# A change to a kernel

A Trainium2 kernel in Tile for eight cores. Each change is traced through the code before it is run; then its result is given, and at the end why.

## The inputs

From the reference program:

~~~python
D_MODEL = 1024
BATCH = 1
SEQ = 512
DEPTH = 2
CHUNK = 64
N_MIXERS = 2
N_CONV_LAYERS = (DEPTH + 1) // 2
N_SSD_LAYERS = DEPTH // 2
N_MOD = 6
EPS = 1e-6
SC_WIDTH = 3
M_EXPAND = 2
M_D_INNER = M_EXPAND * D_MODEL
M_HEAD_DIM = 64
M_N_HEADS = M_D_INNER // M_HEAD_DIM
M_N_GROUPS = 8
M_HEADS_PER_GROUP = M_N_HEADS // M_N_GROUPS
M_D_STATE = 128
M_CONV_WIDTH = 4
M_CONV_DIM = M_D_INNER + 2 * M_N_GROUPS * M_D_STATE
M_IN_DIM = M_D_INNER + M_CONV_DIM + M_N_HEADS
SSD_CHUNK = CHUNK
D_FF = -(-8 * D_MODEL // (3 * 256)) * 256
kernel_name = "hybrid_shortconv_ssd_streaming_trunk"
_drawn_inputs = setup_float32
def setup_float32(seed: int = 0) -> dict:
    key = jax.random.key(0)
    ks = jax.random.split(key, 20)
    f32 = jnp.float32
    nrm = lambda k, shape, scale: jax.random.normal(k, shape, f32) * scale
    dt_init = jnp.exp(jax.random.uniform(ks[11], (N_SSD_LAYERS, M_N_HEADS), f32,
                                         np.log(1e-3), np.log(1e-1)))
    return {
        "x": nrm(ks[0], (BATCH, SEQ, D_MODEL), 1.0),
        "c": nrm(ks[1], (BATCH, D_MODEL), 1.0),
        "ada_w": nrm(ks[2], (D_MODEL, DEPTH * N_MOD * D_MODEL), 0.5 * D_MODEL ** -0.5),
        "ada_b": nrm(ks[3], (DEPTH * N_MOD * D_MODEL,), 0.02),
        "norm_g": 1.0 + nrm(ks[4], (DEPTH, 4, D_MODEL), 0.02),
        "a_w_in": nrm(ks[5], (N_CONV_LAYERS, D_MODEL, 3 * D_MODEL), D_MODEL ** -0.5),
        "a_conv_w": nrm(ks[6], (N_CONV_LAYERS, SC_WIDTH, D_MODEL), SC_WIDTH ** -0.5),
        "a_w_out": nrm(ks[7], (N_CONV_LAYERS, D_MODEL, D_MODEL), D_MODEL ** -0.5),
        "m_w_in": nrm(ks[8], (N_SSD_LAYERS, D_MODEL, M_IN_DIM), D_MODEL ** -0.5),
        "m_conv_w": nrm(ks[9], (N_SSD_LAYERS, M_CONV_WIDTH, M_CONV_DIM), M_CONV_WIDTH ** -0.5),
        "m_conv_b": nrm(ks[10], (N_SSD_LAYERS, M_CONV_DIM), 0.02),
        "m_dt_bias": dt_init + jnp.log(-jnp.expm1(-dt_init)),
        "m_a_log": jnp.log(jax.random.uniform(ks[12], (N_SSD_LAYERS, M_N_HEADS), f32, 1.0, 16.0)),
        "m_d": 1.0 + nrm(ks[13], (N_SSD_LAYERS, M_N_HEADS), 0.1),
        "m_norm_g": 1.0 + nrm(ks[14], (N_SSD_LAYERS, M_D_INNER), 0.02),
        "m_w_out": nrm(ks[15], (N_SSD_LAYERS, M_D_INNER, D_MODEL), M_D_INNER ** -0.5),
        "f_w_in": nrm(ks[16], (DEPTH, D_MODEL, 2 * D_FF), D_MODEL ** -0.5),
        "f_w_out": nrm(ks[17], (DEPTH, D_FF, D_MODEL), D_FF ** -0.5),
    }
def setup_float32(seed=0):
    import zlib
    import numpy as np
    out = dict(_drawn_inputs(seed))
    spreads = {}
    factors = {'norm_g': 2.715, 'm_conv_b': 8.0, 'm_d': 28.264, 'm_norm_g': 42.831}
    for name, (base, spread) in spreads.items():
        noise = np.random.default_rng([zlib.crc32(name.encode()), seed]).standard_normal(out[name].shape)
        drawn = base * np.exp(spread * noise) if base else spread * noise
        out[name] = __import__('jax').numpy.asarray(drawn.astype(out[name].dtype))
    for name, factor in factors.items():
        out[name] = (out[name] * factor).astype(out[name].dtype)
    return out
def setup_inputs():
    return {k: jnp.asarray(v).astype(jnp.bfloat16) for k, v in setup_float32(0).items()}
~~~

## The kernel

This version passes the check below. Parts that the changes do not touch are left out, as marked.

~~~python
from concourse import mybir, bass
F32 = mybir.dt.float32
BF = mybir.dt.bfloat16
I32 = mybir.dt.int32
ALU = mybir.AluOpType
ACTF = mybir.ActivationFunctionType
AX = mybir.AxisListType
G8 = [list(range(8))]
ET = mybir.EngineType
CORES = ("core_a", "core_b", "hbm")
P = 128
T = 512
NPC = 2
PT = T // NPC
ST = PT // 8
CH = 128
NCH = PT // CH
FF = 352
EPS = 1e-6
def input_shard_spec():
    return {
        "c": (None, CORES),
        "ada_w": (CORES, None),
        "a_conv_w": (None, None, CORES),
        "a_w_out": (None, CORES, None),
        "m_dt_bias": (None, CORES),
        "m_a_log": (None, CORES),
        "m_d": (None, CORES),
        "m_norm_g": (None, CORES),
        "m_w_out": (None, CORES, None),
        "f_w_out": (None, CORES, None),
    }
class Op:
    def __init__(self, eng, dur, fn, lat, banks, ready, idx):
        self.eng, self.dur, self.fn, self.lat, self.banks, self.ready, self.idx = eng, dur, fn, lat, banks, ready, idx
        self.preds, self.succs, self.tail, self.uses = {}, [], 0.0, []
class Bank:
    def __init__(self):
        self.left, self.end, self.id = 0, 0.0, None
class Plan:
    def __init__(self):
        self.ops, self.writer, self.readers = [], {}, {}
    def op(self, eng, dur, rd, wr, fn, lat=0.0, banks=(), ready=0.0):
        o = Op(eng, dur, fn, lat, banks, ready, len(self.ops))
        self.ops.append(o)
        def dep(p, raw):
            if p is o:
                return
            d = 0.16 if p.eng != eng else (0.13 if raw and eng != "PE" else 0.0)
            if raw:
                d += p.lat
            o.preds[p] = max(o.preds.get(p, 0.0), d)
        for k in rd:
            if k in self.writer:
                dep(self.writer[k], True)
        for k in wr:
            if k in self.writer:
                dep(self.writer[k], True)
            for r in self.readers.get(k, ()):
                dep(r, False)
        for k in rd:
            self.readers.setdefault(k, []).append(o)
        for k in wr:
            self.writer[k] = o
            self.readers[k] = []
        for k in set(list(rd) + list(wr)):
            if isinstance(k, Bank):
                o.uses.append(k)
                k.left += 1
        return o
    def run(self, start, nbanks, busy, window=0.25):
        for o in self.ops:
            for p in o.preds:
                p.succs.append(o)
        for o in reversed(self.ops):
            o.tail = o.dur + max([s.preds[o] + s.tail for s in o.succs], default=0.0)
        wait = {o: len(o.preds) for o in self.ops}
        ready = {o: max(o.ready, start) for o in self.ops}
        cand = [o for o in self.ops if not wait[o]]
        free = {"PE": start, "ACT": start, "DVE": start, "POOL": start, "SP": start}
        pool = [(busy.get(i, start), i) for i in range(nbanks)]
        placed = 0
        while cand:
            best = None
            starts = []
            for o in cand:
                s = max(ready[o], free[o.eng])
                if o.banks:
                    if len(pool) < len(o.banks):
                        continue
                    pool.sort()
                    s = max(s, pool[len(o.banks) - 1][0])
                starts.append((s, o))
            assert starts, "no PSUM bank"
            s0, o0 = min(starts, key=lambda x: (x[0], -x[1].tail))
            s, o = max(((s, o) for s, o in starts if o.eng == o0.eng and s <= s0 + window), key=lambda x: (x[1].tail, -x[0]))
            cand.remove(o)
            for b in o.banks:
                b.id = pool.pop(0)[1]
            end = s + o.dur
            free[o.eng] = end
            o.fn()
            placed += 1
            for b in o.uses:
                b.left -= 1
                b.end = max(b.end, end)
                if not b.left:
                    pool.append((b.end + 0.16, b.id))
            for n in o.succs:
                ready[n] = max(ready[n], end + n.preds[o])
                wait[n] -= 1
                if not wait[n]:
                    cand.append(n)
        assert placed == len(self.ops), "cycle"
def kernel(tc, ins, outs):
    from contextlib import ExitStack
    nc = tc.nc
    out = outs[0]
    V, A, PE, PL, SP = nc.vector, nc.scalar, nc.tensor, nc.gpsimd, nc.sync
    with ExitStack() as es:
        es.enter_context(nc.allow_low_precision("bf16 matmul operands"))
        es.enter_context(nc.allow_non_contiguous_dma("small vectors"))
        const = es.enter_context(tc.tile_pool(name="const", bufs=1))
        wp = es.enter_context(tc.tile_pool(name="w", bufs=1))
        big = es.enter_context(tc.tile_pool(name="big", bufs=1))
        wk = es.enter_context(tc.tile_pool(name="wk", bufs=1))
        psum = es.enter_context(tc.tile_pool(name="psum", bufs=1, space=bass.MemoryType.PSUM))
        pbank = [psum.tile([P, 512], F32, name=f"bank{i}") for i in range(8)]
        def bank(i, dt=F32):
            return pbank[i][:] if dt == F32 else pbank[i][:].bitcast(dt)
        cvec = const.tile([P, 1], BF, name="cvec")
        v1 = const.tile([96, P], BF, name="v1")
        v2 = const.tile([96, P], BF, name="v2")
        with tc.manual_schedule(engines={ET.Activation}):
            A.dma_start(out=cvec[:], in_=ins["c"][0, :].rearrange("(p o) -> p o", o=1))
            A.preload_act_table_set("natural_log_exp_and_others")
            A.dma_start(out=v1[:], in_=ins["ada_b"][:].rearrange("(j q) -> j q", q=P))
            A.dma_start(out=v2[0:64, :], in_=ins["norm_g"][:, :, :].rearrange("i n (f q) -> (i n f) q", q=P))
            A.dma_start(out=v2[64:67, :], in_=ins["a_conv_w"][0, :, :])
        pid = SP.partition_id()
        queue = []
        depth = [4]
        mixing = [False]
        def load(out, in_):
            i = SP.dma_start(out=out, in_=in_)
            if len(queue) >= depth[0]:
                tc.add_manual_dep(i.ins, queue[-depth[0]].ins.name,
                                  mybir.DependencyInfo(mybir.DependencyClass.Sync, mybir.DependencyReason.DATA),
                                  reason="short load queue")
            queue.append(i)
            if mixing[0]:
                issue_small()
        smalls = []
        def small(out, in_):
            smalls.append((out, in_))
        def issue_small():
            if smalls:
                o, i = smalls.pop(0)
                SP.dma_start(out=o, in_=i)
# ... lines 160 to 166 left out
        cb0 = const.tile([1, 4, P], BF, name="cb0")
        small(cb0[0:1, 0:2, :],
                     ins["m_conv_b"][0:1, bass.ds(pid * 256, 256)].rearrange("o (j q) -> o j q", q=P))
        for k in range(2):
            small(cb0[0:1, 2 + k, :], ins["m_conv_b"][0:1, bass.ds(pid * P + 2048 + 1024 * k, P)])
        dtb = const.tile([P, 4], BF, name="dtb")
        small(dtb[:], ins["m_dt_bias"][0:1, :].to_broadcast([P, 4]))
        alog = const.tile([P, 4], BF, name="alog")
        small(alog[:], ins["m_a_log"][0:1, :].to_broadcast([P, 4]))
        dsk = const.tile([P, 2], BF, name="dsk")
        dv = ins["m_d"][0, :].rearrange("(b h) -> h b", h=2)
        for h in range(2):
            small(dsk[64 * h:64 * h + 64, :], dv[h:h + 1, :].to_broadcast([64, 2]))
        ada = wp.tile([P, 96, P], BF, name="ada", tag="sh1")
        adav = ins["ada_w"][:, :].rearrange("p (j q) -> p j q", q=P)
        def load_ada(lo, hi):
            for j in range(lo, hi, 8):
                load(ada[:, j:j + 8, :], adav[:, j:j + 8, :])
        xboth = wp.tile([P, 8, 1024], BF, name="xboth", tag="sh0")
        xin = xboth[:, 0:4, :]
        xn = xboth[:, 4:8, :]
        xv = ins["x"][0, :, :].rearrange("(k p) d -> p k d", p=P)
        load(xin[:, 0, :], xv[:, 0, :])
        load_ada(0, 8)
        load(xin[:, 1, :], xv[:, 1, :])
        load_ada(8, 16)
        load(xin[:, 2, :], xv[:, 2, :])
        load(xin[:, 3, :], xv[:, 3, :])
        wa = wp.tile([P, 8, 3, P], BF, name="wa")
        for b in (1, 2, 0):
            for kh in range(2):
                load(wa[:, 4 * kh:4 * kh + 4, b, :],
                             ins["a_w_in"][0, 512 * kh:512 * kh + 512, bass.ds(pid * P + b * 1024, P)].rearrange("(k p) q -> p k q", p=P))
        load_ada(16, 48)
        wao = wp.tile([P, 8, P], BF, name="wao")
        load(wao[:], ins["a_w_out"][0, :, :].rearrange("p (f q) -> p f q", q=P))
        xo = const.tile([ST * NPC, 1024], BF, name="xo")
        for q in range(NPC):
            load(xo[q * ST:(q + 1) * ST, :], ins["x"][0, bass.ds(pid * ST + q * PT, ST), :])
        wfi, wfo = [], []
        def load_ffn(i):
            w = wp.tile([P, 8, 2, FF], BF, name=f"wfi{i}")
            for kh in range(2):
                for b in range(2):
                    load(w[:, 4 * kh:4 * kh + 4, b, :],
                                 ins["f_w_in"][i, 512 * kh:512 * kh + 512, bass.ds(pid * FF + b * 2816, FF)].rearrange("(k p) q -> p k q", p=P))
            wo = wp.tile([P, 3, 1024], BF, name=f"wfo{i}")
            for k in range(2):
                load(wo[:, k, :], ins["f_w_out"][i, k * P:(k + 1) * P, :])
            load(wo[0:96, 2, :], ins["f_w_out"][i, 256:352, :])
            wfi.append(w)
            wfo.append(wo)
        load_ffn(0)
        mixing[0] = True
        depth[0] = 2
        load_ada(48, 96)
        wm = wp.tile([P, 8, 772], BF, name="wm")
        def wmcol(lo, n, off):
            for kh in range(2):
                load(wm[:, 4 * kh:4 * kh + 4, lo:lo + n],
                             ins["m_w_in"][0, 512 * kh:512 * kh + 512, bass.ds(off, n)].rearrange("(k p) q -> p k q", p=P))
        wmcol(512, 128, pid * 128 + 4096)
        wmcol(640, 128, pid * 128 + 5120)
        wmcol(768, 4, pid * 4 + 6144)
        wmcol(256, 256, pid * 256 + 2048)
        wmcol(0, 256, pid * 256)
        depth[0] = 1
        wmo = wp.tile([P, 2, 1024], BF, name="wmo")
        for k in range(2):
            load(wmo[:, k, :], ins["m_w_out"][0, k * P:(k + 1) * P, :])
        load_ffn(1)
        while smalls:
            issue_small()
        ident = const.tile([P, P], BF, name="ident")
        PL.memset(ident[:], 0.0)
        PL.affine_select(out=ident[:], in_=ident[:], compare_op=ALU.not_equal, fill=1.0, base=0,
                         pattern=[[-1, P]], channel_multiplier=1)
        ident8 = const.tile([P, P], BF, name="ident8")
        V.tensor_scalar(out=ident8[:], in0=ident[:], scalar1=0.125, scalar2=None, op0=ALU.mult)
        onesm = const.tile([P, P], BF, name="onesm")
        V.memset(onesm[:], 1.0 / 1024.0)
        onesf = const.tile([P, P], F32, name="onesf")
        V.memset(onesf[:], 1.0)
        onesr = const.tile([1, PT], BF, name="onesr")
        V.memset(onesr[:], 1.0)
        epsc = const.tile([P, 1], F32, name="epsc")
        V.memset(epsc[:], EPS)
        trif = const.tile([P, P], F32, name="trif")
        trib = const.tile([P, P], BF, name="trib")
        neg = const.tile([P, 4, P], BF, name="neg")
        def ssd_consts():
            PL.affine_select(out=trif[:], in_=onesf[:], compare_op=ALU.is_ge, fill=0.0, base=0,
                             pattern=[[1, P]], channel_multiplier=-1)
            PL.memset(neg[:], 0.0)
            for h in range(4):
                PL.affine_select(out=neg[:, h, :], in_=neg[:, h, :], compare_op=ALU.is_ge, fill=-1e30, base=0,
                                 pattern=[[1, P]], channel_multiplier=-1)
        def rsqrt(dst, ms, tmp):
            A.activation(out=tmp, in_=ms, func=ACTF.Ln, bias=epsc[:])
            A.activation(out=dst, in_=tmp, func=ACTF.Exp, scale=-0.5)
        def sigmoid(t, src):
            A.activation(out=t, in_=src, func=ACTF.Exp, scale=-1.0)
            A.activation(out=t, in_=t, func=ACTF.Ln, bias=1.0)
            A.activation(out=t, in_=t, func=ACTF.Exp, scale=-1.0)
        csg = const.tile([P, 1], F32, name="csg")
        with tc.high_priority():
            sigmoid(csg[:], cvec[:])
        sc = const.tile([P, 1], BF, name="sc")
        PL.tensor_tensor(out=sc[:], in0=csg[:], in1=cvec[:], op=ALU.mult)
        vt = const.tile([P, 192], F32, name="vt")
        modt = const.tile([P, 96], F32, name="modt")
        allps = {}
        def mod_dot(lo, hi, pm):
            PE.matmul(pm[:, 0:hi - lo], lhsT=v1[:], rhs=ident8[0:96, lo:hi], start=True, stop=False)
            for j in range(lo, hi):
                PE.matmul(pm[:, j - lo:j - lo + 1], lhsT=ada[:, j, :], rhs=sc[:], start=False, stop=j == hi - 1)
        def mod_share(lo, hi):
            n = hi - lo
            allps[lo] = const.tile([P, 8, n], F32, name=f"allp{lo}")
            with tc.collective(replica_groups=G8, shared_outs=[allps[lo][:]], sems=1, stream=f"m{lo}") as cc:
                inc = cc.remote_dma_broadcast_einops(allps[lo][:], parts[lo][:], remote_sem=cc.sems[0], repeat="R p f -> S p R f")
                cc.wait_inc(cc.sems[0], inc, acquire=[allps[lo][:]])
        parts = {lo: const.tile([P, hi - lo], F32, name=f"part{lo}") for lo, hi in ((0, 16), (16, 48), (48, 96))}
        def mod_fin(lo, hi):
            V.tensor_reduce(out=modt[:, lo:hi], in_=allps[lo][:].rearrange("p r j -> p j r"), axis=AX.X, op=ALU.add)
        def vec_transpose():
            pv = bank(1, BF)
            PE.transpose(pv[:, 0:67], v2[0:67, :], ident[0:67, 0:67])
            V.tensor_copy(vt[:, 96:163], pv[:, 0:67])
        Sv = const.tile([P, 4, 8], F32, name="Sv")
        Gv = const.tile([P, 4, 8], F32, name="Gv")
        def modj(L, k):
            return modt[:, (L * 3 + k) * 8:(L * 3 + k + 1) * 8]
        def ng(L, post):
            o = 96 + ((L // 2) * 4 + (L % 2) * 2 + post) * 8
            return vt[:, o:o + 8]
        def mod_pre(L):
            V.scalar_tensor_tensor(out=Sv[:, L, :], in0=modj(L, 1), scalar=1.0, in1=ng(L, 0), op0=ALU.add, op1=ALU.mult)
        def mod_post(L):
            V.tensor_tensor(out=Gv[:, L, :], in0=modj(L, 2), in1=ng(L, 1), op=ALU.mult)
        hfull = [big.tile([P, 8, 8, ST], BF, name=f"h{q}") for q in range(NPC)]
        xr = [big.tile([P, 8, ST], F32, name=f"xr{q}") for q in range(NPC)]
        dga = const.tile([P, 3, P], BF, name="dga")
        ssq = const.tile([P, 4], F32, name="ssq")
        rst = const.tile([P, 4], F32, name="rst")
        rlt = const.tile([P, 4], F32, name="rlt")
        def xhat(k):
            V.tensor_scalar(out=xn[:, k, :], in0=xin[:, k, :], scalar1=rst[:, k:k + 1], scalar2=None, op0=ALU.mult)
# ... lines 315 to 322 left out
        def first_h(q, f):
            o = hin[q][f // 4][:, f % 4, :]
            s = pts[q, f // 4][:, (f % 4) * 256:(f % 4 + 1) * 256]
            if f // 4:
                A.activation(out=o, in_=s, func=ACTF.Identity, scale=Sv[:, 0, f:f + 1], bias=modt[:, f:f + 1])
            else:
                V.tensor_scalar(out=o, in0=s, scalar1=Sv[:, 0, f:f + 1], scalar2=modt[:, f:f + 1],
                                op0=ALU.mult, op1=ALU.add)
        def sqa(k):
            A.activation(out=xn[:, k, :], in_=xin[:, k, :], func=ACTF.Square, scale=1.0 / 32.0, accum_out=ssq[:, k:k + 1])
        pts = {}
        hin = [[wk.tile([P, 4, PT], BF, name=f"hi{q}{fh}") for fh in range(2)] for q in range(NPC)]
        with tc.manual_schedule(engines={ET.Activation, ET.DVE, ET.PE}):
# ... lines 336 to 352 left out
            rsqrt(rst[:, 2:4], ssq[:, 2:4], rlt[:, 2:4])
        plan = Plan()
        op = plan.op
        COL = 0.00053
        def pv_(b, dt=F32):
            return bank(b.id, dt)
        ys = [wk.tile([P, 8, 8, ST], BF, name=f"ys{q}") for q in range(NPC)]
        ya = [wk.tile([P, 8, 8, ST], BF, name=f"ya{q}") for q in range(NPC)]
        held = []
        def y_partial(q, blocks):
            nb = len(blocks)
            bs = [Bank() for _ in range(4)]
            held.append(bs)
            passes = [list(range(nb))] if nb < 3 else [list(range(nb - 1)), [nb - 1]]
            def mm(fp, ps):
                for i in range(2):
                    for n in ps:
                        w, rhs, _ = blocks[n]
                        PE.matmul(pv_(bs[fp])[:, i * PT:(i + 1) * PT], lhsT=w(fp * 2 + i), rhs=rhs,
                                  start=n == 0 and i == 0, stop=n == nb - 1 and i == 1)
            def evac(fp):
                o = ys[q][:, :, 2 * fp:2 * fp + 2, :].rearrange("p r f t -> p f r t")
                i_ = pv_(bs[fp]).rearrange("p (f r t) -> p f r t", f=2, t=ST)
                if fp % 2:
                    V.tensor_copy(o, i_)
                else:
                    A.copy(o, i_)
            for ps in passes:
                for fp in range(4):
                    new = () if ps[0] else (bs if nb == 3 and fp == 0 else () if nb == 3 else (bs[fp],))
                    hold = [("hold", id(bs))]
                    op("PE", COL * PT * 2 * len(ps), [k for n in ps for k in blocks[n][2]] + ([] if len(new) == 4 else hold),
                       [bs[fp]] + (hold if len(new) == 4 else []),
                       lambda fp=fp, ps=ps: mm(fp, ps), banks=new)
                    if ps[-1] == nb - 1:
                        op("DVE" if fp % 2 else "ACT", 0.6 if fp % 2 else 0.48, [bs[fp]], [f"ys{q}.{fp}"], lambda fp=fp: evac(fp))
            def send():
                with tc.collective(replica_groups=G8, shared_outs=[ya[q][:]], sems=1, stream=f"q{q}") as cc:
# ... lines 391 to 395 left out
        def bcf(ap):
            return ap.unsqueeze(2).to_broadcast([P, 8, ST])
        def bct(ap):
            return ap.unsqueeze(1).to_broadcast([P, 8, ST])
        csq = [wk.tile([P, 8, ST], BF, name=f"csq{q}") for q in range(NPC)]
        cgy = [wk.tile([P, 8, ST], F32, name=f"cgy{q}") for q in range(NPC)]
        ct1 = [wk.tile([P, 8, ST], F32, name=f"ct1{q}") for q in range(NPC)]
        crl = [wk.tile([P, ST], F32, name=f"crl{q}") for q in range(NPC)]
        crs = [wk.tile([P, ST], F32, name=f"crs{q}") for q in range(NPC)]
        hs = [wk.tile([P, 8, ST], BF, name=f"hs{q}") for q in range(NPC)]
        osd = [wk.tile([ST, 1024], BF, name=f"os{q}") for q in range(NPC)]
        def op_rsqrt(ms, col, n, q, dst, tmp, kd, kt):
            op("ACT", 0.18, [ms], [kt], lambda: A.activation(out=tmp, in_=col(), func=ACTF.Ln, bias=epsc[:]))
            op("ACT", 0.12, [kt], [kd], lambda: A.activation(out=dst, in_=tmp, func=ACTF.Exp, scale=-0.5))
        def chain(L, q):
            py, ms, ms2 = Bank(), Bank(), Bank()
            def isum():
                for s in range(8):
                    PE.matmul(pv_(py)[:, 0:PT], lhsT=ident[:], rhs=ya[q][:, s, :, :].rearrange("p f t -> p (f t)"),
                              start=s == 0, stop=s == 7)
            def mean(b):
                for f in range(8):
                    PE.matmul(pv_(b)[:, 0:ST], lhsT=onesm[:], rhs=csq[q][:, f, :], start=f == 0, stop=f == 7)
            def pyv():
                return pv_(py)[:, 0:PT].rearrange("p (f t) -> p f t", t=ST)
            mk = "mod1" if L < 2 else "mod2"
            mk2 = "mod1" if L < 1 else "mod2"
            op("PE", COL * PT * 8, [f"ya{q}"], [py], isum, banks=(py,))
            op("ACT", 0.27, [py], [f"csq{q}"], lambda: A.activation(out=csq[q][:], in_=pyv(), func=ACTF.Square))
            op("DVE", 0.34, [py, mk], [f"cgy{q}"], lambda: V.tensor_tensor(out=cgy[q][:], in0=pyv(), in1=bcf(Gv[:, L, :]), op=ALU.mult))
            op("PE", 0.2, [f"csq{q}"], [ms], lambda: mean(ms), banks=(ms,))
            op_rsqrt(ms, lambda: pv_(ms)[:, 0:ST], ST, q, crs[q][:], crl[q][:], f"crs{q}", f"crl{q}")
            op("DVE", 0.34, [f"cgy{q}", f"crs{q}"], [f"ct1{q}"],
               lambda: V.tensor_tensor(out=ct1[q][:], in0=cgy[q][:], in1=bct(crs[q][:]), op=ALU.mult))
            if L == 3:
                fin = Bank()
                op("DVE", 0.34, [f"ct1{q}", f"xr{q}"], [f"hs{q}"],
                   lambda: V.tensor_tensor(out=hs[q][:], in0=ct1[q][:], in1=xr[q][:], op=ALU.add))
                def turn():
                    for f in range(8):
                        PE.transpose(pv_(fin, BF)[0:ST, f * P:(f + 1) * P], hs[q][:, f, :], ident[:])
                def send():
                    orc = wp.tile([ST, 8, 1024], BF, name=f"orc{q}", tag=f"sh{q}")
                    with tc.collective(replica_groups=G8, shared_outs=[orc[:]], sems=1, stream=f"q{q}") as cc:
                        inc = cc.remote_dma_broadcast_einops(orc[:], osd[q][:], remote_sem=cc.sems[0], repeat="R p e -> S p R e")
                        cc.wait_inc(cc.sems[0], inc, acquire=[orc[:]])
                    SP.dma_start(out=out[0, q * PT:(q + 1) * PT, :].rearrange("(r t) d -> t r d", t=ST), in_=orc[:])
                op("PE", 0.6, [f"hs{q}"], [fin], turn, banks=(fin,))
                op("ACT", 0.5, [fin], [f"os{q}a"], lambda: A.copy(osd[q][:, 0:512], pv_(fin, BF)[0:ST, 0:512]))
                op("DVE", 0.6, [fin], [f"os{q}b"], lambda: V.tensor_copy(osd[q][:, 512:1024], pv_(fin, BF)[0:ST, 512:1024]))
                op("POOL", 0.1, [f"os{q}a", f"os{q}b"], [], send, lat=6.0)
                return
            op("DVE", 0.34, [f"ct1{q}", f"xr{q}"], [f"xr{q}"],
               lambda: V.tensor_tensor(out=xr[q][:], in0=ct1[q][:], in1=xr[q][:], op=ALU.add))
            op("ACT", 0.31, [f"xr{q}"], [f"csq{q}"], lambda: A.activation(out=csq[q][:], in_=xr[q][:], func=ACTF.Square))
            op("DVE", 0.34, [f"xr{q}", mk2], [f"cgy{q}"],
               lambda: V.tensor_tensor(out=cgy[q][:], in0=xr[q][:], in1=bcf(Sv[:, L + 1, :]), op=ALU.mult))
            op("PE", 0.2, [f"csq{q}"], [ms2], lambda: mean(ms2), banks=(ms2,))
            op_rsqrt(ms2, lambda: pv_(ms2)[:, 0:ST], ST, q, crs[q][:], crl[q][:], f"crs{q}", f"crl{q}")
            op("DVE", 0.34, [f"cgy{q}", f"crs{q}"], [f"ct1{q}"],
               lambda: V.tensor_tensor(out=ct1[q][:], in0=cgy[q][:], in1=bct(crs[q][:]), op=ALU.mult))
            op("DVE", 0.34, [f"ct1{q}", mk2], [f"hs{q}"],
               lambda: V.tensor_tensor(out=hs[q][:], in0=ct1[q][:], in1=bcf(modj(L + 1, 0)), op=ALU.add))
            def send():
                with tc.collective(replica_groups=G8, shared_outs=[hfull[q][:]], sems=1, stream=f"q{q}") as cc:
                    inc = cc.remote_dma_broadcast_einops(
                        hfull[q][:].rearrange("p r f t -> p r (f t)"), hs[q][:].rearrange("p f t -> p (f t)"),
                        remote_sem=cc.sems[0], repeat="R p e -> S p R e")
                    cc.wait_inc(cc.sems[0], inc, acquire=[hfull[q][:]])
            op("POOL", 0.1, [f"hs{q}"], [f"h{q}"], send, lat=2.3)
        def proj(dst, q, w):
            for k in range(8):
                PE.matmul(dst, lhsT=w(k), rhs=hfull[q][:, :, k, :], start=k == 0, stop=k == 7)
        def op_proj(q, w, n=P, ready=0.0):
            b = Bank()
            op("PE", COL * PT * 8, [f"h{q}"], [b], lambda: proj(pv_(b)[0:n, 0:PT], q, w), banks=(b,), ready=ready)
            return b
        def start(q):
            bs = [Bank(), Bank()]
            for k in (2 * q, 2 * q + 1):
                if q:
                    op("DVE", 0.4, [], [f"xn{k}"], lambda k=k: xhat(k))
            def flips(fh):
                pts[q, fh] = pt = pv_(bs[fh], BF)
                for i in range(4):
                    for kk in range(2):
                        PE.transpose(pt[:, i * 256 + kk * P:i * 256 + (kk + 1) * P],
                                     xn[:, 2 * q + kk, (4 * fh + i) * P:(4 * fh + i + 1) * P], ident[:])
            for fh in range(2):
                if q:
                    op("PE", 0.6, [f"xn{2 * q}", f"xn{2 * q + 1}"], [bs[fh]], lambda fh=fh: flips(fh), banks=(bs[fh],))
            for i in range(4):
                for fh in range(2):
                    f = 4 * fh + i
                    op("ACT" if fh else "DVE", 0.45 if fh else 0.32, [bs[fh]] if q else [], [f"hin{q}"] if f == 7 else [f"hin{q}.{f}"],
                       lambda f=f: first_h(q, f))
        def extras():
            b, b2, b3, b4 = Bank(), Bank(), Bank(), Bank()
            op("PE", 0.9, [], [b], lambda: mod_dot(16, 48, pv_(b)), banks=(b,), ready=15.0)
            op("DVE", 0.1, [b], ["part16"], lambda: V.tensor_copy(parts[16][:], pv_(b)[:, 0:32]))
            op("POOL", 0.1, ["part16"], ["allp16"], lambda: mod_share(16, 48), lat=2.5)
            op("DVE", 0.75, ["allp16"], ["mod1"], lambda: (mod_fin(16, 48), mod_post(0), mod_pre(1), mod_post(1)))
            def rows():
                for f in range(8):
                    PE.transpose(pv_(b2, BF)[:, f * 64:(f + 1) * 64], xo[:, f * P:(f + 1) * P], ident[0:64, 0:64])
            op("PE", 0.5, [], [b2], rows, banks=(b2,), ready=17.0)
            for q in range(NPC):
                op("DVE", 0.33, [b2], [f"xr{q}"], lambda q=q: V.tensor_copy(
                    xr[q][:], pv_(b2, BF)[:, 0:512].rearrange("p (f t) -> p f t", t=64)[:, :, q * ST:(q + 1) * ST]))
        def extras2():
            b, b2 = Bank(), Bank()
            op("PE", 1.35, [], [b], lambda: mod_dot(48, 96, pv_(b)), banks=(b,), ready=38.0)
            op("DVE", 0.1, [b], ["part48"], lambda: V.tensor_copy(parts[48][:], pv_(b)[:, 0:48]))
            op("POOL", 0.1, ["part48"], ["allp48"], lambda: mod_share(48, 96), lat=3.0)
            op("DVE", 1.0, ["allp48"], ["mod2"],
               lambda: (mod_fin(48, 96), mod_pre(2), mod_post(2), mod_pre(3), mod_post(3)))
            op("POOL", 1.5, [], ["trif"], ssd_consts, ready=35.0)
            op("DVE", 0.15, ["trif"], ["trib"], lambda: V.tensor_copy(trib[:], trif[:]))
            op("PE", 0.1, [], [b2], lambda: PE.transpose(pv_(b2, BF)[:, 0:85], v2[0:85, :], ident[0:85, 0:85]), banks=(b2,), ready=38.0)
            op("DVE", 0.1, [b2], ["vm"], lambda: V.tensor_copy(vm[:], pv_(b2, BF)[:, 67:85]))
            for i in range(16):
                op("DVE", 0.165, ["vm"], [f"dgm{i // 4}"] if i % 4 == 3 else [f"dgm{i // 4}.{i}"],
                   lambda b=i // 4, k=i % 4: V.tensor_scalar(out=dgm[:, b, k, :], in0=ident[:], scalar1=vm[:, 4 * b + k:4 * b + k + 1],
                                                             scalar2=None, op0=ALU.mult))
            op("DVE", 0.1, ["vm"], ["dskf"], lambda: V.tensor_copy(dskf[:], dsk[:]))
            for i in range(2):
                op("DVE", 0.165, ["dskf"], [f"dgd{i}"],
                   lambda b=i: V.tensor_scalar(out=dgd[:, b, :], in0=ident[:], scalar1=dskf[:, b:b + 1], scalar2=None, op0=ALU.mult))
            op("ACT", 0.1, ["vm"], ["na0"], lambda: A.activation(out=na[:], in_=alog[:], func=ACTF.Exp))
            op("DVE", 0.1, ["na0"], ["na"], lambda: V.tensor_scalar(out=na[:], in0=na[:], scalar1=-1.0, scalar2=None, op0=ALU.mult))
            op("DVE", 0.05, [], ["pre0"], lambda: V.memset(pre[:, :, 0:3], 0.0))
        cv = big.tile([P, 2 + T], BF, name="cv")
        V.memset(cv[:, 0:2], 0.0)
        csb = [wk.tile([P, PT], BF, name=f"csb{q}") for q in range(NPC)]
        bsb = [wk.tile([P, PT], BF, name=f"bsb{q}") for q in range(NPC)]
        bu = [wk.tile([P, PT], BF, name=f"bu{q}") for q in range(NPC)]
        def conv_mixer(q):
            def proj0(b, s):
                for n, k in enumerate((0, 4, 1, 5, 2, 6, 3, 7)):
                    PE.matmul(pv_(b)[:, 0:PT], lhsT=wa[:, k, s, :], rhs=hin[q][k // 4][:, k % 4, :], start=n == 0, stop=n == 7)
            hk = [f"hin{q}"] + [f"hin{q}.{f}" for f in range(7)]
            bc, bv, bb, b4 = Bank(), Bank(), Bank(), Bank()
            op("PE", 1.3, hk, [bc], lambda: proj0(bc, 1), banks=(bc,))
            op("ACT", 0.27, [bc], [f"csb{q}"], lambda: A.copy(csb[q][:], pv_(bc)[:, 0:PT]))
            op("PE", 1.3, hk, [bv], lambda: proj0(bv, 2), banks=(bv,))
            op("DVE", 0.34, [bv, f"csb{q}"], [f"cv{q}"],
               lambda: V.tensor_tensor(out=cv[:, 2 + q * PT:2 + (q + 1) * PT], in0=pv_(bv)[:, 0:PT], in1=csb[q][:], op=ALU.mult))
            op("PE", 1.3, hk, [bb], lambda: proj0(bb, 0), banks=(bb,))
            op("ACT", 0.27, [bb], [f"bsb{q}"], lambda: A.copy(bsb[q][:], pv_(bb)[:, 0:PT]))
            def taps():
                for k in range(3):
                    PE.matmul(pv_(b4)[:, 0:PT], lhsT=dga[:, k, :], rhs=cv[:, q * PT + k:q * PT + k + PT], start=k == 0, stop=k == 2)
            op("PE", 0.45, [f"cv{i}" for i in range(q + 1)], [b4], taps, banks=(b4,))
            op("DVE", 0.34, [b4, f"bsb{q}"], [f"bu{q}"],
               lambda: V.tensor_tensor(out=bu[q][:], in0=pv_(b4)[:, 0:PT], in1=bsb[q][:], op=ALU.mult))
            y_partial(q, [(lambda f: wao[:, f, :], bu[q][:], [f"bu{q}"])])
        gu = [wk.tile([P, 3, PT], BF, name=f"gu{q}") for q in range(NPC)]
        fth = [wk.tile([P, PT], F32, name=f"fth{m}") for m in range(3)]
        def ffn(i, q):
            for m in range(3):
                n = 128 if m < 2 else 96
                rdy = (24.0 if m == 0 else 0.0) if i == 0 else 0.0
                bg = op_proj(q, lambda k, m=m, n=n: wfi[i][:, k, 0, m * P:m * P + n], n, rdy)
                th = fth[m][0:n, :]
                op("ACT", 0.27, [bg], [f"fth{m}"], lambda bg=bg, th=th, n=n: A.activation(out=th, in_=pv_(bg)[0:n, 0:PT], func=ACTF.Exp, scale=-1.0))
                op("ACT", 0.31, [], [f"fth{m}"], lambda th=th: A.activation(out=th, in_=th, func=ACTF.Ln, bias=1.0))
                op("ACT", 0.31, [], [f"fth{m}"], lambda th=th: A.activation(out=th, in_=th, func=ACTF.Exp, scale=-1.0))
                bu_ = op_proj(q, lambda k, m=m, n=n: wfi[i][:, k, 1, m * P:m * P + n], n)
                op("DVE", 0.34, [bg], [f"fth{m}"],
                   lambda bg=bg, th=th, n=n: V.tensor_tensor(out=th, in0=th, in1=pv_(bg)[0:n, 0:PT], op=ALU.mult))
                op("DVE", 0.34, [bu_, f"fth{m}"], [f"gu{q}.{m}"],
                   lambda b=bu_, th=th, n=n, m=m: V.tensor_tensor(out=gu[q][0:n, m, :], in0=th, in1=pv_(b)[0:n, 0:PT], op=ALU.mult))
            blocks = []
            for m in range(3):
                n = 128 if m < 2 else 96
                blocks.append((lambda f, m=m, n=n: wfo[i][0:n, m, f * P:(f + 1) * P], gu[q][0:n, m, :], [f"gu{q}.{m}"]))
            y_partial(q, blocks)
        vm = const.tile([P, 18], F32, name="vm")
        dgm = const.tile([P, 4, 4, P], BF, name="dgm")
        dgd = const.tile([P, 2, P], BF, name="dgd")
        na = const.tile([P, 4], F32, name="na")
        dskf = const.tile([P, 2], F32, name="dskf")
        pre = big.tile([P, 4, 4 + T], BF, name="pre")
        xbc = big.tile([P, 4, T], BF, name="xbc")
        state = big.tile([P, 4, 64], F32, name="state")
        stateb = big.tile([P, 4, 64], BF, name="stateb")
        sth = [wk.tile([P, 2 * PT], F32, name=f"sth{i}") for i in range(2)]
        def op_sig(b, t, key):
            op("ACT", 0.48, [b], [key], lambda: A.activation(out=t, in_=pv_(b), func=ACTF.Exp, scale=-1.0))
            op("ACT", 0.52, [], [key], lambda: A.activation(out=t, in_=t, func=ACTF.Ln, bias=1.0))
            op("ACT", 0.52, [], [key], lambda: A.activation(out=t, in_=t, func=ACTF.Exp, scale=-1.0))
        sM = [wk.tile([P, 4, P], BF, name=f"sM{c}") for c in range(NCH)]
        sxw = [wk.tile([P, 4, 64], BF, name=f"sxw{c}") for c in range(NCH)]
        sy1 = [wk.tile([P, 256], F32, name=f"sy1{c}") for c in range(NCH)]
        sy2 = [wk.tile([P, 256], BF, name=f"sy2{c}") for c in range(NCH)]
        def ssd(q):
            t0 = q * PT
            n = 4 * NCH
            def wt(name, shape, dt=F32):
                return wk.tile(shape, dt, name=f"{name}{q}")
# ... lines 596 to 601 left out
            for b in (2, 3, 0, 1):
                bk = op_proj(q, lambda k, b=b: wm[:, k, 256 + b * P:256 + (b + 1) * P])
                op("DVE" if b % 2 else "ACT", 0.33 if b % 2 else 0.27, [bk, "pre0"], [f"pre{b}.{q}"],
                   lambda b=b, bk=bk: (V.tensor_copy if b % 2 else A.copy)(pre[:, b, 3 + t0:3 + t0 + PT], pv_(bk)[:, 0:PT]))
            bd, bc = Bank(), Bank()
            def dts():
                for c in range(NCH):
                    for k in range(8):
                        PE.matmul(pv_(bd)[:, 4 * c:4 * c + 4], lhsT=hc[:, k, c * CH:(c + 1) * CH], rhs=wm[:, k, 768:772], start=k == 0, stop=k == 7)
            dx, ab, dt, ldt = wt("sdx", [P, NCH, 4]), wt("sab", [P, NCH, 4]), wt("sdt", [P, NCH, 4]), wt("sldt", [P, n])
            da, dah, dal = wt("sda", [P, NCH, 4]), wt("sdah", [P, NCH, 4], BF), wt("sdal", [P, NCH, 4], BF)
            ecd, bE, dte, wst = wt("secd", [P, 2, NCH, 4]), wt("sbE", [P, n]), wt("sdte", [P, n]), wt("swst", [P, NCH, 4])
            K = lambda s: f"{s}{q}"
            op("PE", 0.5, yk, [bd], dts, banks=(bd,))
            op("DVE", 0.08, [bd], [K("dx")], lambda: V.tensor_tensor(
                out=dx[:], in0=pv_(bd)[:, 0:n].rearrange("p (c h) -> p c h", h=4), in1=dtb[:].unsqueeze(1).to_broadcast([P, NCH, 4]), op=ALU.add))
            op("DVE", 0.08, [K("dx")], [K("ab")], lambda: V.scalar_tensor_tensor(
                out=ab[:], in0=dx[:], scalar=-1.0, in1=dx[:], op0=ALU.mult, op1=ALU.max))
            op("ACT", 0.1, [], [K("ab")], lambda: A.activation(out=ab[:], in_=ab[:], func=ACTF.Exp, scale=-1.0))
            op("ACT", 0.1, [], [K("ab")], lambda: A.activation(out=ab[:], in_=ab[:], func=ACTF.Ln, bias=1.0))
            op("DVE", 0.08, [K("ab"), K("dx")], [K("dt")], lambda: V.scalar_tensor_tensor(
                out=dt[:], in0=dx[:], scalar=1e-30, in1=ab[:], op0=ALU.max, op1=ALU.add))
            op("ACT", 0.1, [K("dt")], [K("ldt")], lambda: A.activation(out=ldt[:], in_=dt[:].rearrange("p c h -> p (c h)"), func=ACTF.Ln))
            op("DVE", 0.08, [K("dt"), "na"], [K("da")], lambda: V.tensor_tensor(
                out=da[:], in0=dt[:], in1=na[:].unsqueeze(1).to_broadcast([P, NCH, 4]), op=ALU.mult))
            op("DVE", 0.08, [K("da")], [K("dah")], lambda: V.tensor_copy(dah[:], da[:]))
            op("DVE", 0.08, [K("da"), K("dah")], [K("dal")], lambda: V.tensor_tensor(out=dal[:], in0=da[:], in1=dah[:], op=ALU.subtract))
            def cums():
                PE.matmul(pv_(bc)[:, 0:n], lhsT=trif[:], rhs=da[:].rearrange("p c h -> p (c h)"), start=True, stop=True)
                PE.matmul(pv_(bc)[:, n:2 * n], lhsT=onesf[:], rhs=da[:].rearrange("p c h -> p (c h)"), start=True, stop=True)
            op("PE", 0.4, [K("da"), "trif"], [bc], cums, banks=(bc,))
            op("DVE", 0.08, [bc, K("ldt")], [K("bE")], lambda: V.tensor_tensor(out=bE[:], in0=ldt[:], in1=pv_(bc)[:, 0:n], op=ALU.subtract))
            op("DVE", 0.08, [bc, K("bE")], [K("dte")], lambda: V.tensor_tensor(out=dte[:], in0=pv_(bc)[:, n:2 * n], in1=bE[:], op=ALU.add))
            op("ACT", 0.08, [bc], [K("ecd")], lambda: A.activation(
                out=ecd[:].rearrange("p a c h -> p (a c h)"), in_=pv_(bc)[:, 0:2 * n], func=ACTF.Exp))
            op("ACT", 0.1, [K("dte")], [K("wst")], lambda: A.activation(out=wst[:].rearrange("p c h -> p (c h)"), in_=dte[:], func=ACTF.Exp))
            E = wt("sE", [P, NCH, 4, P], BF)
            for c in range(NCH):
                bp = Bank()
                def decays(c=c, bp=bp):
                    pcs = pv_(bp)
                    for h in range(4):
                        o = pcs[:, h * P:(h + 1) * P]
                        PE.matmul(o, lhsT=dah[:, c, h:h + 1].to_broadcast([P, P]), rhs=trib[:], start=h == 0, stop=False)
                        PE.matmul(o, lhsT=dal[:, c, h:h + 1].to_broadcast([P, P]), rhs=trib[:], start=False, stop=h == 3)
                    PE.matmul(pcs, lhsT=ident[:], rhs=neg[:].rearrange("p h l -> p (h l)"), start=False, stop=True,
                              skip_group_check=True)
                op("PE", 0.85, [K("dah"), K("dal"), "trib", "trif"], [bp], decays, banks=(bp,))
                for h in range(4):
                    op("ACT", 0.25, [bp, K("bE")], [f"E{q}{c}{h}"], lambda c=c, h=h, bp=bp: A.activation(
                        out=E[:, c, h, :], in_=pv_(bp)[:, h * P:(h + 1) * P], func=ACTF.Exp, bias=bE[:, 4 * c + h:4 * c + h + 1]))
            for b2 in (1, 0):
                bk = Bank()
                for i in range(2):
                    b = 2 * b2 + i
                    def taps(b=b, i=i, bk=bk):
                        for k in range(4):
                            PE.matmul(pv_(bk)[:, i * PT:(i + 1) * PT], lhsT=dgm[:, b, k, :], rhs=pre[:, b, t0 + k:t0 + k + PT],
                                      start=k == 0, stop=False)
                        PE.matmul(pv_(bk)[:, i * PT:(i + 1) * PT], lhsT=cb0[:, b, :], rhs=onesr[:], start=False, stop=True)
                    op("PE", COL * PT * 5, [f"pre{b}.{x}" for x in range(q + 1)] + [f"dgm{b}"], [bk], taps, banks=() if i else (bk,))
                op_sig(bk, sth[b2][:], f"sth{b2}")
                op("DVE", 0.6, [bk, f"sth{b2}"], [f"xbc{b2}.{q}"], lambda b2=b2, bk=bk: V.tensor_tensor(
                    out=xbc[:, 2 * b2:2 * b2 + 2, t0:t0 + PT], in0=sth[b2][:].rearrange("p (b t) -> p b t", b=2),
                    in1=pv_(bk).rearrange("p (b t) -> p b t", b=2), op=ALU.mult))
            bz = Bank()
            for c in range(NCH):
                def zs(c=c):
                    for k in range(8):
                        PE.matmul(pv_(bz)[:, c * PT:(c + 1) * PT], lhsT=hc[:, k, c * CH:(c + 1) * CH], rhs=wm[:, k, 0:256],
                                  start=k == 0, stop=k == 7)
                op("PE", COL * PT * 8, yk, [bz], zs, banks=() if c else (bz,))
            op_sig(bz, sth[1][:], "sth1")
            sz = wt("ssz", [P, NCH, PT], BF)
            op("DVE", 0.6, [bz, "sth1"], [K("sz")], lambda: V.tensor_tensor(
                out=sz[:].rearrange("p c e -> p (c e)"), in0=sth[1][:], in1=pv_(bz), op=ALU.mult))
            ss, rl, rg = wt("sss", [P, NCH]), wt("srl", [P, NCH]), wt("srg", [P, NCH])
            yz, yt, yn = wt("syz", [P, NCH, 256], BF), wt("syt", [P, NCH, 256], BF), wt("syn", [P, 2, PT], BF)
            bn = Bank()
            for c in range(NCH):
                tc0 = t0 + c * CH
                first = q == 0 and c == 0
                last = q == NPC - 1 and c == NCH - 1
                Kc = lambda s, c=c: f"{s}{q}{c}"
                cbs, xb_ = wt(f"scb{c}", [P, P], BF), wt(f"sxb{c}", [P, 3 * P], BF)
                M, xw, y1, y2 = sM[c], sxw[c], sy1[c], sy2[c]
                b1, b2_, by = Bank(), Bank(), Bank()
                op("PE", 0.08, [f"xbc1.{q}"], [b1], lambda b1=b1, tc0=tc0: PE.matmul(
                    pv_(b1)[:, 0:P], lhsT=xbc[:, 2, tc0:tc0 + CH], rhs=xbc[:, 3, tc0:tc0 + CH], start=True, stop=True), banks=(b1,))
                op("ACT", 0.16, [b1], [Kc("cbs")], lambda b1=b1, cbs=cbs: A.copy(cbs[:], pv_(b1)[:, 0:P]))
                def flip3(b2_=b2_, tc0=tc0):
                    for b in (2, 0, 1):
                        PE.transpose(pv_(b2_, BF)[:, b * P:(b + 1) * P], xbc[:, b, tc0:tc0 + CH], ident[:])
                op("PE", 0.22, [f"xbc1.{q}", f"xbc0.{q}"], [b2_], flip3, banks=(b2_,))
                op("ACT", 0.37, [b2_], [Kc("sxb")], lambda b2_=b2_, xb_=xb_: A.copy(xb_[:], pv_(b2_, BF)[:, 0:384]))
                op("DVE", 0.34, [f"E{q}{c}{h}" for h in range(4)] + [Kc("cbs")], [f"M.{c}"], lambda c=c, M=M, cbs=cbs: V.tensor_tensor(
                    out=M[:], in0=E[:, c], in1=cbs[:].unsqueeze(1).to_broadcast([P, 4, P]), op=ALU.mult))
                if not last:
                    op("DVE", 0.34, [b2_, K("wst")], [f"xw.{c}"], lambda c=c, b2_=b2_, xw=xw: V.tensor_tensor(
                        out=xw[:], in0=pv_(b2_, BF)[:, 0:256].rearrange("p (h e) -> p h e", h=4),
                        in1=wst[:, c, :].unsqueeze(2).to_broadcast([P, 4, 64]), op=ALU.mult))
                def ymm(c=c, by=by, M=M, xb_=xb_, first=first, tc0=tc0):
                    Y = pv_(by)
                    for b in range(2):
                        PE.matmul(Y[:, b * P:(b + 1) * P], lhsT=xbc[:, b, tc0:tc0 + CH], rhs=dgd[:, b, :], start=b == 0, stop=b == 1)
                    for h in range(4):
                        PE.matmul(Y[:, h * 64:(h + 1) * 64], lhsT=M[:, h, :], rhs=xb_[:, h * 64:(h + 1) * 64], start=False,
                                  stop=True, skip_group_check=True)
                    if not first:
                        PE.matmul(Y[:, 256:512], lhsT=xbc[:, 3, tc0:tc0 + CH], rhs=stateb[:].rearrange("p h e -> p (h e)"),
                                  start=False, stop=True, skip_group_check=True)
                op("PE", 0.45, [f"M.{c}", Kc("sxb"), f"xbc0.{q}", f"xbc1.{q}", "dgd0", "dgd1"] + ([] if first else ["stateb"]), [by], ymm, banks=(by,))
                if not last:
                    bs = Bank()
                    op("PE", 0.15, [Kc("sxb"), f"xw.{c}"], [bs], lambda bs=bs, xb_=xb_, xw=xw: PE.matmul(
                        pv_(bs)[:, 0:256], lhsT=xb_[:, 256:384], rhs=xw[:].rearrange("p h e -> p (h e)"), start=True, stop=True), banks=(bs,))
                    if first:
                        op("DVE", 0.33, [bs], ["state"], lambda bs=bs: V.tensor_copy(
                            state[:], pv_(bs)[:, 0:256].rearrange("p (h e) -> p h e", h=4)))
                    else:
                        op("DVE", 0.34, [K("ecd")], ["state"], lambda c=c: V.tensor_tensor(
                            out=state[:], in0=state[:], in1=ecd[:, 1, c, :].unsqueeze(2).to_broadcast([P, 4, 64]), op=ALU.mult))
                        op("DVE", 0.34, [bs], ["state"], lambda bs=bs: V.tensor_tensor(
                            out=state[:], in0=state[:], in1=pv_(bs)[:, 0:256].rearrange("p (h e) -> p h e", h=4), op=ALU.add))
                    op("POOL", 0.35, ["state"], ["stateb"], lambda: PL.tensor_copy(stateb[:], state[:]))
                if first:
                    op("DVE", 0.34, [by, K("sz")], [Kc("yz")], lambda c=c, by=by: V.tensor_tensor(
                        out=yz[:, c, :], in0=pv_(by)[:, 0:256], in1=sz[:, c, :], op=ALU.mult))
                else:
                    op("DVE", 0.34, [by, K("ecd")], [f"y1.{c}"], lambda c=c, by=by, y1=y1: V.tensor_tensor(
                        out=y1[:].rearrange("p (h e) -> p h e", h=4), in0=pv_(by)[:, 256:512].rearrange("p (h e) -> p h e", h=4),
                        in1=ecd[:, 0, c, :].unsqueeze(2).to_broadcast([P, 4, 64]), op=ALU.mult))
                    op("DVE", 0.34, [by, f"y1.{c}"], [f"y2.{c}"], lambda by=by, y1=y1, y2=y2: V.tensor_tensor(
                        out=y2[:], in0=y1[:], in1=pv_(by)[:, 0:256], op=ALU.add))
                    op("DVE", 0.2, [f"y2.{c}", K("sz")], [Kc("yz")], lambda c=c, y2=y2: V.tensor_tensor(
                        out=yz[:, c, :], in0=y2[:], in1=sz[:, c, :], op=ALU.mult))
                op("ACT", 0.4, [Kc("yz")], [Kc("yt"), Kc("ss")], lambda c=c: A.activation(
                    out=yt[:, c, :], in_=yz[:, c, :], func=ACTF.Square, scale=1.0 / 16.0, accum_out=ss[:, c:c + 1]))
                op("ACT", 0.19, [Kc("ss")], [Kc("rl")], lambda c=c: A.activation(out=rl[:, c:c + 1], in_=ss[:, c:c + 1], func=ACTF.Ln, bias=epsc[:]))
                op("ACT", 0.1, [Kc("rl")], [Kc("rg")], lambda c=c: A.activation(out=rg[:, c:c + 1], in_=rl[:, c:c + 1], func=ACTF.Exp, scale=-0.5))
                op("DVE", 0.2, [Kc("yz"), Kc("rg")], [Kc("yt")], lambda c=c: V.tensor_scalar(
                    out=yt[:, c, :], in0=yz[:, c, :], scalar1=rg[:, c:c + 1], scalar2=None, op0=ALU.mult))
                def back(c=c):
                    for b in range(2):
                        PE.transpose(pv_(bn, BF)[:, b * PT + c * CH:b * PT + (c + 1) * CH], yt[:, c, b * P:(b + 1) * P], ident[:])
                op("PE", 0.15, [Kc("yt")], [bn], back, banks=() if c else (bn,))
            op("ACT", 0.36, [bn], [K("yn0")], lambda: A.activation(out=yn[:, 0, :], in_=pv_(bn, BF)[:, 0:PT], func=ACTF.Copy, scale=vm[:, 16:17]))
            op("DVE", 0.26, [bn], [K("yn1")], lambda: V.tensor_scalar(
                out=yn[:, 1, :], in0=pv_(bn, BF)[:, PT:2 * PT], scalar1=vm[:, 17:18], scalar2=None, op0=ALU.mult))
            y_partial(q, [(lambda f, b=b: wmo[:, b, f * P:(f + 1) * P], yn[:, b, :], [K(f"yn{b}")]) for b in range(2)])
        DEPTH4 = 4
        start(0)
        start(1)
        for L in range(DEPTH4):
            for q in range(NPC):
                if L == 0:
                    conv_mixer(q)
                    if q == 0:
                        extras()
                elif L == 2:
                    ssd(q)
                else:
                    ffn(L // 2, q)
            for q in range(NPC):
                chain(L, q)
                if L == 0 and q == 0:
                    extras2()
        with tc.manual_schedule(engines={ET.PE, ET.Pool, ET.DVE, ET.Activation}):
            plan.run(9.0, 8, {2: 12.0, 3: 12.0, 0: 9.0, 1: 9.0})
~~~

## The check

Each version is built for the chip and then run in the instruction-level simulator with its race detector on. The run must end, and the outputs must be finite and agree with the reference within bounds. A version can fail by a data race, a semaphore race, a deadlock, NaN or inf, wrong values, a read of memory that it has not written, or a refusal by the build. The simulator fills memory that was never written with NaN and refuses most reads of bytes that still belong to an earlier tile. Tile gives a tile its slot at its first write; tiles of one tag take their slots in the order in which the code first writes them, while other ready work may be reordered; a deadlock over slots is found when the kernel is built.

## Change 1, to the kernel above

~~~diff
--- before.py
+++ after.py
@@ -17,6 +17,9 @@
 NCH = PT // CH
 FF = 352
 EPS = 1e-6
+LEAD = [[3.0, 0.0]] * 4
+LEADC = 2.0
+LEADX = 10.0
 def input_shard_spec():
     return {
         "c": (None, CORES),
@@ -39,10 +42,11 @@
         self.left, self.end, self.id = 0, 0.0, None
 class Plan:
     def __init__(self):
-        self.ops, self.writer, self.readers = [], {}, {}
+        self.ops, self.writer, self.readers, self.lead = [], {}, {}, 0.0
     def op(self, eng, dur, rd, wr, fn, lat=0.0, banks=(), ready=0.0):
         o = Op(eng, dur, fn, lat, banks, ready, len(self.ops))
         self.ops.append(o)
+        o.lead = self.lead
         def dep(p, raw):
             if p is o:
                 return
@@ -92,12 +96,13 @@
                     s = max(s, pool[len(o.banks) - 1][0])
                 starts.append((s, o))
             assert starts, "no PSUM bank"
-            s0, o0 = min(starts, key=lambda x: (x[0], -x[1].tail))
-            s, o = max(((s, o) for s, o in starts if o.eng == o0.eng and s <= s0 + window), key=lambda x: (x[1].tail, -x[0]))
+            s0, o0 = min(starts, key=lambda x: (x[0], -x[1].tail - x[1].lead))
+            s, o = max(((s, o) for s, o in starts if o.eng == o0.eng and s <= s0 + window), key=lambda x: (x[1].tail + x[1].lead, -x[0]))
             cand.remove(o)
             for b in o.banks:
                 b.id = pool.pop(0)[1]
             end = s + o.dur
+            o.at = s
             free[o.eng] = end
             o.fn()
             placed += 1
@@ -216,6 +221,7 @@
             load(wo[0:96, 2, :], ins["f_w_out"][i, 256:352, :])
             wfi.append(w)
             wfo.append(wo)
+        depth[0] = 2
         load_ffn(0)
         mixing[0] = True
         depth[0] = 2
@@ -754,17 +760,21 @@
         start(1)
         for L in range(DEPTH4):
             for q in range(NPC):
+                plan.lead = LEAD[L][q]
                 if L == 0:
                     conv_mixer(q)
                     if q == 0:
+                        plan.lead = LEADX
                         extras()
                 elif L == 2:
                     ssd(q)
                 else:
                     ffn(L // 2, q)
             for q in range(NPC):
+                plan.lead = LEAD[L][q] + LEADC
                 chain(L, q)
                 if L == 0 and q == 0:
+                    plan.lead = 0.0
                     extras2()
         with tc.manual_schedule(engines={ET.PE, ET.Pool, ET.DVE, ET.Activation}):
             plan.run(9.0, 8, {2: 12.0, 3: 12.0, 0: 9.0, 1: 9.0})
~~~

### Trace

1. The diff, hunk by hunk.
 - Constants `LEAD`, `LEADC`, `LEADX`: Python floats, no memory.
 - `Plan.__init__` and `op`: a `lead` value is stored on each op; `preds` and `banks` are not altered.
 - `run`: both selection keys add `lead` to `tail`, so the emission order of plan ops and the PSUM bank numbers popped can change; `o.at = s` is new.
 - `depth[0] = 2` before `load_ffn(0)`: waits among SP loads into `wfi0` and `wfo0`.
 - Main loop: sets `plan.lead` before `conv_mixer`, `extras`, `ssd`, `ffn`, `chain` and `extras2`.

2. Python. `self.lead` starts at 0.0, so `start(0)` and `start(1)` get 0. `LEAD` has 4 rows of [3.0, 0.0], indexed by L 0..3 and q 0..1. The rows alias one list, but nothing writes to it. The resulting values are 3 and 0 for mixers, 5 and 2 for chains, 10 for `extras`, 0 for `extras2`. After `extras` leaves 10, the next trip sets `plan.lead = LEAD[L][q]`. `Op` has no `__slots__`, so `o.lead` and `o.at` are legal; nothing printed reads `o.at`. The keys are numbers, so no `Op` is ever compared.

3. The load hunk. `load` adds a Sync dependency on `queue[-depth[0]]` when `len(queue) >= depth[0]`. More than a dozen loads are queued by then, so the first `wfi0` load waits for the second-last `xo`/`wao` load, and later ones for two back. Can this form a cycle? Each edge points to an earlier SP DMA, and those depend only on earlier ones too. `mixing[0]` is still False, so no small load moves. Only timing changes.

4. What reordering can break. `op` builds edges at registration, in an unchanged call order, and `run` emits an op only when `wait[n]` reaches zero. So only an access lacking an edge can be emitted on the wrong side of its partner. The places without a full key need a search.

5. `first_h(0, f)` has `[bs[fh]] if q else []`: for q = 0 no bank key. Its source `pts[0, ...]` is set in left-out lines; the busy table `{2: 12.0, 3: 12.0, ...}` holds banks 2 and 3 back until 12.0. Could a new order take one before the reads are emitted? ACT has four at 0.45 from 9.0, ending at 10.8. DVE has `xhat(2)`, `xhat(3)` and four at 0.32: 0.8 + 1.28, ending near 11.1; `pre0` adds 0.05. All have lead 0, so their ranking among themselves is as before. Ops with positive lead are blocked early: `conv_mixer` needs all of `hk`, and `extras` has `ready=15.0` and 17.0. An op that takes bank 2 or 3 has s at least 12.0 and is not picked while the minimum start is earlier, beyond the 0.25 window. Banks 0, 1 and 4..7 sort first. The reads come first.

6. The `dgm` keys. Only i % 4 == 3 writes `dgm{b}`; i = 0, 1, 2 write `dgm0.0` and so on, which no op reads. `taps` reads all four k. A `taps` emitted before k = 0..2 would read unwritten memory. Do the leads cause that? Those twelve ops have tail 0.165, so they lost every DVE contest already; adding 3 or 5 to a rival does not change that rank. They go when no rival starts within 0.25 µs. They become ready shortly after 38, when `vm` is copied.

7. Their room: 12 × 0.165 is about 2 µs. In `ffn` one m costs PE 2 × 0.00053 × 256 × 8, about 2.17 µs, against DVE 0.68, leaving well over 1 µs idle per m. In `chain`, DVE also idles between `cgy` and `ct1` while PE and ACT run the mean and the two rsqrt ops. Before any `taps` of `ssd(0)` comes the chain of L = 1, a send with lat 2.3, and projections of 1.08 µs each. The missing edge is a real weakness, but the plan's gaps put the twelve writes first by a large margin.

8. Other short keys. `hin` uses `f == 7` for the bare key, but `hk` lists all seven others. `vm` in the `yn` ops and `activation(... Exp)` for `na` follow through `dgm` and `na0`. `neg` comes with `trif`, which `decays` reads. The second and third `fth` and `sth` ops list only a write, and `dep(self.writer[k], True)` orders them. `pre0` is read by each `pre{b}.{q}` copy. `xr{q}` is registered in `extras` before the first `chain`, `mod2` in `extras2` before its first reader in `chain(1, 0)`. Each is closed by a key.

9. PSUM: can the assertion `no PSUM bank` now fire? The danger is q = 1 holding eight banks while waiting on tiles shared with q = 0. In `ffn`, `fth[m]` is shared: q = 1's three `bg` plus its `bu_` wait on q = 0's last use of `fth`. With +3.0 for q = 0, its six projections outrank those of q = 1, whose tails are similar. The lead pushes away from the trap. The same holds for `sth1`, `M.{c}` and `xw.{c}` in `ssd`.

10. The three-block `y_partial` takes four banks at once (`bs if nb == 3 and fp == 0`) and is skipped with `continue` until four are free. Meanwhile it holds none partially. `extras2` has lead 0 and could lag, but its bank is refused only when the pool is empty. No L = 0 or L = 1 `py` waits on `mod2`, since `mk` is `mod1` for L < 2; it cannot be locked out by its own consumers.

11. Bank reuse. A bank returns to the pool only when `b.left` is zero, so every use has been emitted before a new owner. Tile then orders the engines on it. The second-half groups with `start=k == 0` (the `taps` of `ssd`, `zs`) set the clear flag after the first half is complete, since the bank key orders them; the Trainium skill's page on PSUM says only bits are cleared, not data, so the first half survives.

12. Collectives. Eight cores run one program, so the Pool order of `m16`, `m48`, `q0`, `q1` is the same everywhere. Overwriting a peer's `hfull[q]` for layer L + 1 needs every peer's partial sums, which need that peer's `hfull[q]` reads. `orc` reuses tags `sh0` and `sh1`: sending it needs L = 3 sums from all peers, which follow `mod2`, hence every core's `mod_dot(48, 96)` on `ada`; the `xin` readers precede L = 0. The send in `y_partial` and the `yk`/`hc` setup in `ssd` are partly left out, and nothing is claimed for them.

13. Weighing. The change reranks ops inside an unchanged dependency graph and tightens the load queue. The riskiest access is `taps` reading `dgm[:, b, 0..2]`, which the key `[f"dgm{i // 4}"] if i % 4 == 3` covers only partly; it is closed by DVE idle time under `s0, o0 = min(starts, ...)`, which emits those writes long before `ssd(0)`. The second is the early banks, closed by `{2: 12.0, 3: 12.0, ...}`. The forecast is a pass, with a small remainder for the `dgm` order or a bank assertion.

Verdict before the run: it passes the check (chance of passing: 88 in 100).

### Result

The version read memory that it had not written, or went out of bounds.

~~~text
concourse.bass_interp.WorkerFailure: Worker process crashed during simulation: 1 (exit code 1), 2 (exit code 1), 3 (exit code 1), 4 (exit code 1), 5 (exit code 1), 7 (exit code 1), 8 (exit code 1)
Worker 1 raised RuntimeError: Attempt to read data for sbuf tensor dgm_343 (id: 86) accessed memory that's uninitialized
(The other workers' errors are in this exception's `raised`, and on stderr.)
~~~

## Trying a fix

Step 6 names this fault. Worker 1's `dgm_343` (id 86) is the tile `dgm`; its unread keys, such as `dgm0.0`, leave twelve diagonals unordered, and the leads rerank their rivals. `taps` must read all four keys; the other short keys were rechecked and are closed.

~~~diff
--- before.py
+++ after.py
@@ -666,5 +666,6 @@
                                       start=k == 0, stop=False)
                         PE.matmul(pv_(bk)[:, i * PT:(i + 1) * PT], lhsT=cb0[:, b, :], rhs=onesr[:], start=False, stop=True)
-                    op("PE", COL * PT * 5, [f"pre{b}.{x}" for x in range(q + 1)] + [f"dgm{b}"], [bk], taps, banks=() if i else (bk,))
+                    op("PE", COL * PT * 5, [f"pre{b}.{x}" for x in range(q + 1)] + [f"dgm{b}"] + [f"dgm{b}.{4 * b + k}" for k in range(3)],
+                       [bk], taps, banks=() if i else (bk,))
                 op_sig(bk, sth[b2][:], f"sth{b2}")
                 op("DVE", 0.6, [bk, f"sth{b2}"], [f"xbc{b2}.{q}"], lambda b2=b2, bk=bk: V.tensor_tensor(
~~~

Each `taps` gains three predecessors, registered earlier in `extras2`, so no diagonal can be emitted after its reader and no cycle arises. The twelve ops gain long tails and move ahead on DVE, which can alter later bank choices. They take no bank and no new memory is used. A bank assertion, or a second fault hidden by the first in left-out lines, is the remaining risk and looks small. Chance of passing: 90 in 100.

The patched version passed the check.

The run confirms that reading all four keys is enough for this check; the patched version was not run on a chip. The patch cures the fault and gives up no part of the change. Writing `dgm{i // 4}` from every diagonal in `extras2` would also mend it. Not every short key is "closed": `first_h` still has `[bs[fh]] if q else []`, with its q = 0 writer left out, so that remark guessed.

## Why change 1 failed

The deciding rule is in the code: `run` calls an op's `fn()` when it is picked, and Tile then orders accesses by that emission. A write emitted after its reader becomes the reader's successor, however much DVE time was free. The k = 3 slice had an edge, so the early read was of k = 0, 1 or 2; which pick did it was not recounted. Before the change only the resulting pick order protected these lines. A chip would be harmed as well: PE would use stale SBUF bytes as convolution weights.

The trace in hindsight. Step 6 found the missing edge and asked the right question; step 7 dismissed it wrongly, and step 13 repeated that. The 12 × 0.165 sum, 1.98 µs, is right, but it was set against estimated idle time for one half of the tokens. DVE also serves the other half, the `y_partial` evacuations at 0.6 and the rest of `extras2`. Idle time is not enough either: `s <= s0 + window` lets any DVE op starting within 0.25 with a larger `tail` plus `lead` displace these writes.

Step 6's "that rank" argument covers only the DVE contest. It ignores that the leads move rival work in time, and that the transpose feeding `vm` competes on PE with lead 0. Its "shortly after 38" treats `ready=38.0`, a lower bound, as a time. A margin of estimated time cannot replace an edge, and the patched version supplies the edges.

To carry over. When a change alters the priorities of a list scheduler that emits instructions itself, compare every region each op reads or writes with its dependency keys. Count a pair of conflicting accesses that neither a key nor a chain of keys orders as a likely failure unless the new pick order has actually been worked through.
